# A change to a kernel

A Trainium2 kernel in raw Bass. Each change is traced through the code before it is run; then its result is given, and at the end why.

## The inputs

From the reference program:

~~~python
D_MODEL = 1024
BATCH = 1
SEQ = 512
DEPTH = 1
HEAD_DIM = 64
DSA_HEADS = 8
DSA_LATENT = 128
IDX_HEADS = 8
IDX_DIM = 32
DSA_TOPK_MAX = 256
NSA_HEADS = 8
NSA_KV_HEADS = 2
NSA_GROUP = NSA_HEADS // NSA_KV_HEADS
CMP_LEN = 32
CMP_STRIDE = 16
CMP_HIDDEN = 128
SLC_LEN = 64
SLC_TOPN = 16
WINDOW = 512
FORCE_BONUS = 1e6
Q_BLOCK = 128
D_FF = 4 * D_MODEL
RMS_EPS = 1e-6
NEG_INF = -1e30
WIDTH_A = DSA_HEADS * HEAD_DIM
WIDTH_B = NSA_HEADS * HEAD_DIM
NSA_KV_W = NSA_KV_HEADS * HEAD_DIM
COL_SIZES = (WIDTH_A, DSA_LATENT, IDX_HEADS * IDX_DIM, IDX_DIM, IDX_HEADS,
             WIDTH_B, 6 * NSA_KV_W, 3 * NSA_HEADS, 2 * D_MODEL)
D_IN = WIDTH_A + DSA_LATENT + IDX_HEADS * IDX_DIM + IDX_DIM + IDX_HEADS + WIDTH_B + 6 * NSA_KV_W + 3 * NSA_HEADS + 2 * D_MODEL
kernel_name = "hybrid_dsa_nsa_gated_block"
_drawn_inputs = setup_inputs
def setup_inputs(seed: int = 0) -> dict:
    key = jax.random.key(seed)
    ks = jax.random.split(key, 24)
    f32 = jnp.float32
    L, dh = DEPTH, HEAD_DIM
    def nrm(k, shape, scale):
        return jax.random.normal(k, shape, f32) * scale
    def gain(k, n):
        return 1.0 + 0.05 * jax.random.normal(k, (DEPTH, n), f32)
    return {
        "x": nrm(ks[0], (BATCH, SEQ, D_MODEL), 1.0),
        "g_mix": gain(ks[1], D_MODEL),
        "w_in": nrm(ks[2], (L, D_MODEL, D_IN), D_MODEL ** -0.5),
        "g_q_a": gain(ks[3], dh),
        "g_k_a": gain(ks[4], dh),
        "g_lat_a": gain(ks[5], DSA_LATENT),
        "w_uk_a": nrm(ks[6], (L, DSA_LATENT, dh), DSA_LATENT ** -0.5),
        "w_uv_a": nrm(ks[7], (L, DSA_LATENT, dh), DSA_LATENT ** -0.5),
        "g_q_b": gain(ks[8], dh),
        "g_kc_b": gain(ks[9], dh),
        "g_ks_b": gain(ks[10], dh),
        "g_kw_b": gain(ks[11], dh),
        "pe_cmp_b": nrm(ks[12], (L, CMP_LEN, dh), 0.1),
        "phi_k1_b": nrm(ks[13], (L, CMP_LEN * dh, CMP_HIDDEN), (CMP_LEN * dh) ** -0.5),
        "phi_k2_b": nrm(ks[14], (L, CMP_HIDDEN, dh), CMP_HIDDEN ** -0.5),
        "phi_v1_b": nrm(ks[15], (L, CMP_LEN * dh, CMP_HIDDEN), (CMP_LEN * dh) ** -0.5),
        "phi_v2_b": nrm(ks[16], (L, CMP_HIDDEN, dh), CMP_HIDDEN ** -0.5),
        "w_up_a": nrm(ks[17], (L, WIDTH_A, D_MODEL), WIDTH_A ** -0.5),
        "w_up_b": nrm(ks[18], (L, WIDTH_B, D_MODEL), WIDTH_B ** -0.5),
        "w_out": nrm(ks[19], (L, D_MODEL, D_MODEL), D_MODEL ** -0.5),
        "g_mlp": gain(ks[20], D_MODEL),
        "w_ff1": nrm(ks[21], (L, D_MODEL, D_FF), D_MODEL ** -0.5),
        "w_ff2": nrm(ks[22], (L, D_FF, D_MODEL), D_FF ** -0.5),
    }
def setup_inputs(seed=0):
    import zlib
    import numpy as np
    out = dict(_drawn_inputs(seed))
    spreads = {}
    factors = {'g_q_a': 5.941,
     'g_k_a': 7.701,
     'g_lat_a': 3.301,
     'g_q_b': 8.0,
     'g_kc_b': 23.464,
     'g_ks_b': 8.0,
     'g_kw_b': 8.0,
     'pe_cmp_b': 3.113}
    for name, (base, spread) in spreads.items():
        noise = np.random.default_rng([zlib.crc32(name.encode()), seed]).standard_normal(out[name].shape)
        drawn = base * np.exp(spread * noise) if base else spread * noise
        out[name] = __import__('jax').numpy.asarray(drawn.astype(out[name].dtype))
    for name, factor in factors.items():
        out[name] = (out[name] * factor).astype(out[name].dtype)
    return out
~~~

## The kernel

This version passes the check below. Parts that the changes do not touch are left out, as marked.

~~~python
from contextlib import ExitStack
import concourse.bass as bass
from concourse import mybir
F32 = mybir.dt.float32
F32R = mybir.dt.float32r
ALU = mybir.AluOpType
ACT = mybir.ActivationFunctionType
AX = mybir.AxisListType
P = 128
BANK = 512
SLC_LEN, SLC_TOPN, WINDOW, TOPK_MAX = 64, 16, 512, 256
CMP_LEN, CMP_STRIDE = 32, 16
EPS = 1e-6
MASKED = 1e33
FUTURE = -3.0e38
TAKEN = -3.4e38
S, D, DH, LAT = 512, 1024, 64, 128
H, KH, IH, ID = 8, 2, 8, 32
G = H // KH
WA = WB = H * DH
KVW = KH * DH
FF, HID = 4 * D, 128
TT, KT = S // P, D // P
Q_A = 0
IDX = WA
Q_B = IDX + LAT + IH * ID + ID + IH
KV = Q_B + WB
GATE_M = KV + 6 * KVW + 3 * H
C_IDX, C_KV1, C_QB, C_KV2 = range(4)
PROJ = [(IDX, Q_B - IDX), (KV, 3 * KVW), (Q_B, WB), (KV + 3 * KVW, 3 * KVW + 3 * H)]
SLOT = 1024
SLOTS = 4
AHEAD = SLOTS - 1
PARTS = 2
# ... lines 35 to 38 left out
    def gates(m):
        return [("w_in", 0, KT, GATE_M + m * D + i * P, P) for i in range(KT)]
# ... lines 41 to 50 left out
R_GMIX, R_GMLP, R_LAT = 0, KT, 2 * KT
R_QA, R_KA, R_QB, R_KS, R_KW, R_KC = range(2 * KT + 1, 2 * KT + 7)
R_PE = 2 * KT + 7
R_PX = R_PE + CMP_LEN // 2
NG = R_PX + CMP_LEN // 2
FILL = ([0, 2, 1, 5, 3, 2, 3, 4], [3, 2, 2, 5, 0, 1, 1, 3], [0, 3, 0, 0, 1, 2, 1, 2], [2, 1, 5, 0, 1, 2, 0, 3],
# ... lines 57 to 59 left out
TOPK_ROUNDS = ([0, 1, 0, 0, 0, 1, 1, 0], [1, 2, 2, 3, 0, 1, 1, 0], [0, 2, 1, 0, 0, 0, 0, 0],
# ... lines 61 to 63 left out
TAIL = 1
CMP_AT = 20
QA_PLACES = 52, 53, 55, 56, 60, 62, 64, 68
OB_PLACES, OA_PLACES = (70, 80, 81, 82), (85, 95, 96)
WARM = 17
GELU_IN, GELU_CUBE = 0.7978845608028654, 0.044715
class Banks:
    def __init__(self):
        self.uses = [0] * 8
        self.at = {}
    def use(self, key, bank):
        self.uses[bank] += 1
        self.at[key] = (bank, self.uses[bank])
    def __getitem__(self, key):
        return self.at[key]
def hybrid_layer(nc, xT, x, panels_w, gains_w, small_w, phi1_w, out):
    NCMP = (S - CMP_LEN) // CMP_STRIDE + 1
    CP = NCMP + 1
    TOPK = min(TOPK_MAX, S // 4)
# ... lines 83 to 88 left out
    first = {}
# ... lines 90 to 92 left out
    NFF = FF // P
    tiles = []
    p = 4 * len(PROJ)
    def gate_tiles(m, p):
        tiles.extend(("gate", m, i, p + i, KT, 0) for i in range(KT))
        return p + KT
# ... lines 99 to 109 left out
    SLC, WIN, DSA = range(3)
    units = [(br, tt, h) for br in (SLC, WIN, DSA) for tt in range(TT) for h in range(H)]
    NU = len(units)
    T_LAG, PV_LAG = 3, 4
    PROBS = T_LAG + 1
    TAKEN_AT = H + PV_LAG
    RELUS = 4
    pool_panels = range(4 * len(PROJ) + 1, tiles[tile_at["up", 0, 0]][3])
    script = []
    def step(*what):
        script.append(what)
    atoms = [(t, k) for t, tile in enumerate(tiles) for k in range(tile[4])]
    UP_A_ATOM = min(i for i, (t, _) in enumerate(atoms) if t == tile_at[("up", 0, 0)])
# ... lines 123 to 126 left out
    def split_until(p):
        nonlocal next_split
        while next_split <= p:
            parts.extend((next_split, i) for i in range(PARTS))
            next_split += 1
    split_until(SPLIT0 + 1)
    def round_next():
        step("round", *parts[0])
        half_split.append(parts.pop(0))
# ... lines 136 to 138 left out
    def at_unit(u, *what, at=late):
        at.setdefault(u, []).append(what)
# ... lines 141 to 143 left out
    for tt in range(TT):
# ... lines 145 to 151 left out
    QA_ORDER = [(0, 0), (1, 0), (2, 0), (0, 1), (3, 0), (1, 1), (2, 1), (3, 1)]
    for (tt, half), u in zip(QA_ORDER, QA_PLACES):
# ... lines 154 to 158 left out
        for tt, u in enumerate(places):
# ... lines 160 to 189 left out
    SIGMOID_B = 2 * TT * H + 2
# ... lines 191 to 193 left out
        br, tt = min(u // (TT * H), 2), u // H % TT
# ... lines 195 to 238 left out
    while parts or half_split:
        if half_split:
            step("split", *half_split.pop(0))
        if parts:
            round_next()
    assert next_split == OUT0 + AHEAD
    FF1_BANKS = 6
    B_SS, B_RBC = 6, 7
    Y_ORDER = [6, 7, 4, 5, 0, 1, 2, 3]
    bank = Banks()
    def use_set(prefix, s, count=4):
        for i in range(count):
            bank.use((*prefix, i), 4 * s + i % 4)
    use_set(("proj", C_IDX), 0)
    use_set(("proj", C_KV1), 1)
    INDEX_HALVES = [(tt, half) for tt in range(1, TT) for half in range(2)]
# ... lines 255 to 258 left out
    INDEX_UNITS = [(tt, h) for tt in range(1, TT) for h in range(IH)]
# ... lines 260 to 265 left out
    rings = {"S": (0, 1), "O": (2, 3), "PT": (4, 5), "tile": (6, 7)}
    turn = dict.fromkeys(rings, 0)
    def use_ring(ring, key):
        bank.use(key, rings[ring][turn[ring] % 2])
        turn[ring] += 1
# ... lines 271 to 277 left out
            use_ring("PT", ("PT", a[0]))
        elif kind == "pv" and a[0] % 2 == 0:
            use_ring("O", ("O", a[0] // 2))
        elif kind == "tile" and a[1] == 0:
            use_ring("tile", ("tile", a[0]))
    for i in range(KT):
        bank.use(("out", i), i % 6)
    for f in range(NFF):
        bank.use(("ff1", f), (f + 2) % FF1_BANKS)
    bank.use("ss", B_SS)
    bank.use("rbc2", B_RBC)
    for b in range(8):
        bank.use(("y", b), b)
    rounded = ["ki"] + INDEX_HALVES + ["ksT", "ksT", "kaT"]
    rounded += [("qbT", tt, half) for tt in range(TT) for half in range(2) for _ in range(2)]
    rounded += [(kind, *a) for kind, *a in script if kind in ("kcT", "kwT", "qaT")
                for _ in range(1 if kind == "kcT" else 2)]
    QA_TURN = {(half, tt): n for n, (tt, half) in enumerate(QA_ORDER)}
    ROUNDED = {key: i + 1 for i, key in enumerate(rounded)}
    QUERIES = {key: n for n, key in enumerate(key for key in dict.fromkeys(rounded) if key[0] in ("qbT", "qaT"))}
# ... lines 298 to 313 left out
    with ExitStack() as ctx:
        def sem(name):
            return ctx.enter_context(nc.semaphore(name))
        psum = ctx.enter_context(nc.psum_tensor("psum", [P, 8, BANK], F32))
        base = (nc.sbuf_base + 511) // 512 * 512
        names = set()
        def place(name, shape, at, dt=F32):
            assert name not in names
            names.add(name)
            return nc.alloc_sbuf_tensor_at(name, shape, dt, offset=base + at)
        K = 1024
# ... lines 325 to 330 left out
        def place_small(name, shape, dt=F32):
            nonlocal small
            n = 4
            for d in shape[1:]:
                n *= d
            t = place(name, shape, small, dt)
            small += (n + 31) // 32 * 32
            return t
        ident = place_small("ident", [P, P])
        ones = place_small("ones", [P, 2])
        spare = place_small("spare", [P, 2])
        gains = place_small("gains", [P, NG])
        dist = place_small("dist", [P, S])
        rstd_bc = place_small("rstd_bc", [P, S])
        q_scale = place_small("q_scale", [P, H])
        cmp_scale = place_small("cmp_scale", [P, H * CP])
        cmp_valid = place_small("cmp_valid", [P, TT, CP])
        cmp_mask = place_small("cmp_mask", [P, TT, CP])
        neg_half = place_small("neg_half", [P, H * TT])
        xss = place_small("xss", [P, TT])
        xvar = place_small("xvar", [P, 2 * TT])
        xrstd = place_small("xrstd", [P, 2 * TT])
        NORMS = {}
        at = 0
# ... lines 355 to 377 left out
        Z = small + 4 * K
# ... lines 379 to 395 left out
        def two_parts(name, at, apart, n):
            back = 28 if at < 28 else 47
            view = place(name, [P, 2, apart * K // 4], Z + (at - back) * K, F32R)
            return view[:, :, back * K // 4:back * K // 4 + n]
# ... lines 400 to 431 left out
        mT_lo = [place(f"mT_lo{i}", [P, S], Z + k * K, F32R) for i, k in enumerate((0, 2, 4, 6, 8, 10, 16, 18))]
        act = place("act", [P, NFF, S], Z)
        a_lo = place("a_lo", [P, NFF, S], Z, F32R)
        a_hi = place("a_hi", [P, SLOTS, S], Z + 64 * K, F32R)
        sq2 = place("sq2", [P, 2, S], Z + 112 * K)
        sq2_sum = place("sq2_sum", [P, S], Z + 116 * K)
        assert base + Z + 126 * K <= nc.sbuf_usable_end
        bank_full = [sem(f"bank_full{b}") for b in range(8)]
        bank_drained = [sem(f"bank_drained{b}") for b in range(8)]
        stage_loaded = [sem(f"stage_loaded{i}") for i in range(SLOTS)]
        first_loaded = [sem(f"first_loaded{k}") for k in range(KT)]
        hi_done = sem("hi_done")
        split_done = sem("split_done")
# ... lines 445 to 453 left out
        consts = sem("consts")
# ... lines 455 to 484 left out
        cmp_exp = sem("cmp_exp")
        cmp_p = sem("cmp_p")
        m_hi_done = sem("m_hi_done")
        m_lo_done = sem("m_lo_done")
        x2_squared = sem("x2_squared")
        x2_added = sem("x2_added")
        x2_rstd = sem("x2_rstd")
        act_done = sem("act_done")
        a_hi_done = sem("a_hi_done")
        a_lo_done = sem("a_lo_done")
        y_done = sem("y_done")
        dve_chain = sem("dve_chain")
        pool_chain = sem("pool_chain")
        act_chain = sem("act_chain")
        def chained(eng, semaphore):
            count = [0]
            def link(ins):
                count[0] += 1
                ins.then_inc(semaphore, 1)
                eng.wait_ge(semaphore, count[0])
            return link
        def wait_full(eng, key):
            b, n = bank[key]
            eng.wait_ge(bank_full[b], n)
            return psum[:, b, :]
        def wait_drained(eng, key):
            b, n = bank[key]
            eng.wait_ge(bank_drained[b], n)
        def drained(ins, key):
            ins.then_inc(bank_drained[bank[key][0]], 1)
        def wait_released(eng, p):
            kind, what = released[p]
            if kind == "used":
                eng.wait_ge(panel_used, what)
            else:
                wait_full(eng, what)
        def wait_pv(eng, n):
            if n % 2:
                wait_full(eng, ("O", n // 2))
            else:
                eng.wait_ge(pv_done, n // 2 + 1)
        def probT_of(u):
            _, tt, h = units[u]
            place, j0 = probT_place(u // G)
            return probT[:, place, j0:j0 + tt + 1, h % G % 2 * 2 + h % G // 2, :]
        def probT_place(n):
            tt = n // 2 % TT
            return (tt, n % 2 * 2) if tt <= 1 else (n % 2, 0)
        def wait_probT_free(eng, u):
            n = u // G
            before = n - (2, 3, 3, 4, 3, 2, 2, 2)[n % 8]
            if before >= 0:
                wait_pv(eng, before)
        def panel_part(p, part):
            n = size[p]
            if part is None:
                return slice(0, n), PARTS
            return slice(part * n // PARTS, (part + 1) * n // PARTS), 1
        def drains_probT(u):
            return "vector" if units[u][0] == DSA and u % 2 else "scalar"
        def wait_split(eng, p):
            if p in pool_panels:
                eng.wait_ge(pool_split_done, PARTS * (p - pool_panels[0] + 1))
            else:
                eng.wait_ge(split_done, PARTS * (p + 1 - (len(pool_panels) if p > pool_panels[-1] else 0)))
        def out_tile(m, tt):
            return (o_b[:, tt, :, :], tt) if m else (o_a[:, tt % 2, :, :], TT + tt)
        def gate_order(t):
            _, m, i = tiles[t][:3]
            return i if m else KT + i
# ... lines 555 to 557 left out
        def _(sp):
            def load_panel(p):
                if p >= SLOTS:
                    wait_released(sp, p - SLOTS)
                src = panels_w[start_of[p]:start_of[p] + P * size[p]].rearrange("(q n) -> q n", q=P)
                sp.dma_start(stage[:, p % SLOTS, 0:size[p]], src).then_inc(stage_loaded[p % SLOTS], 16)
            def load_xT(k):
                sp.dma_start(xT_in[:, k, :], xT[k * P:(k + 1) * P, :]).then_inc(xT_loaded[k], 16)
            half = size[0] // 2
            for k in range(KT):
                load_xT(k)
                p, part = divmod(k, 2)
                src = panels_w[start_of[p]:start_of[p] + P * size[p]].rearrange("(q n) -> q n", q=P)
                cols = slice(part * half, (part + 1) * half)
                sp.dma_start(stage[:, p, cols], src[:, cols]).then_inc(first_loaded[k], 16)
            for tt in range(TT):
                sp.dma_start(x_in[:, tt, :], x[tt * P:(tt + 1) * P, :]).then_inc(x_loaded[tt], 16)
            sp.dma_start(smalls[:, :, :], small_w.rearrange("p (a d) -> p a d", a=4)).then_inc(small_loaded, 16)
            for p in range(4, 8):
                load_panel(p)
            for i in range(2):
                sp.dma_start(phi1[i][:, :, :], phi1_w[i].rearrange("p (j h) -> p j h", h=HID)).then_inc(phi1_loaded, 16)
            for p in range(8, OUT0 + SLOTS):
                load_panel(p)
            sp.wait_ge(oT_lo_done, 2 * TT)
            sp.dma_start(x2T[:, :, :], xT.rearrange("(k p) t -> p k t", p=P)).then_inc(x_reloaded, 16)
            for p in range(OUT0 + SLOTS, len(panels)):
                load_panel(p)
            for i, b in enumerate(Y_ORDER):
                sp.wait_ge(y_done, i + 1)
                sp.dma_start(out[b * P:(b + 1) * P, :], x2T[:, b, :]).then_inc(stored, 16)
            sp.wait_ge(stored, 16 * 8)
        CONSTS_ALL = 3 + 1 + 2 * H + 3 + 1
        @block.gpsimd
        def _(pool):
            link = chained(pool, pool_chain)
            link(nc.gpsimd.memset(ident[:, :], 0.0))
            nc.gpsimd.affine_select(out=ident[:, :], in_=ident[:, :], compare_op=ALU.not_equal, fill=1.0, base=0,
                                    pattern=[[-1, P]], channel_multiplier=1).then_inc(consts, 1)
            nc.gpsimd.memset(neg_half[:, :], -0.5).then_inc(consts, 1)
            nc.gpsimd.memset(ones[:, :], 1.0).then_inc(consts, 1)
            pool.wait_ge(consts, 3)
            link(nc.gpsimd.iota(dist[:, :], pattern=[[-1, S]], base=S - P, channel_multiplier=1,
                                allow_small_or_imprecise_dtypes=True))
            nc.gpsimd.affine_select(out=dist[:, S - P:S], in_=dist[:, S - P:S], compare_op=ALU.is_ge, fill=MASKED,
                                    base=0, pattern=[[-1, P]], channel_multiplier=1).then_inc(consts, 1)
            for h in range(H):
                nc.gpsimd.memset(q_scale[:, h:h + 1], -float(2 ** (h + 1)) * DH ** -0.5).then_inc(consts, 1)
                nc.gpsimd.memset(cmp_scale[:, h * CP:(h + 1) * CP], -float(2.0 ** -(h + 1))).then_inc(consts, 1)
            for t in (gel_k[:, :, :], gel_v[:, :, :, :], vc_diag[:, :, :, :]):
                nc.gpsimd.memset(t, 0.0).then_inc(consts, 1)
            link(nc.gpsimd.memset(cmp_valid[:, :, :], 1.0))
            link(nc.gpsimd.affine_select(out=cmp_valid[:, :, :], in_=cmp_valid[:, :, :], compare_op=ALU.is_ge,
                                         fill=0.0, base=1 - CMP_LEN, pattern=[[P, TT], [-CMP_STRIDE, CP]],
                                         channel_multiplier=1))
            nc.gpsimd.tensor_scalar(cmp_mask[:, :, :], cmp_valid[:, :, :], -1.0, 1e30, ALU.add, ALU.mult)\
                .then_inc(consts, 1)
            for tt in range(TT):
                pool.wait_ge(x_squared, tt + 1)
                link(nc.gpsimd.tensor_scalar(xvar[:, tt:tt + 1], xss[:, tt:tt + 1], 1.0 / D, EPS, ALU.mult, ALU.add))
                nc.gpsimd.tensor_tensor(xrstd[:, tt:tt + 1], xvar[:, tt:tt + 1], neg_half[:, 0:1], ALU.pow)\
                    .then_inc(x_rstd, 1)
            def rstd(name):
                i, cols = NORMS[name]
                rows = CP * KH if name == "kc" else P
                n = cols.stop - cols.start
                pool.wait_ge(norm_summed, i)
                nc.gpsimd.tensor_tensor(nrstd[0:rows, cols], nvar[0:rows, cols], neg_half[0:rows, 0:n], ALU.pow)\
                    .then_inc(norm_rstd, 1)
            def scale_q(name, dst, q, heads, done):
                i, cols = NORMS[name]
                r = nrstd[:, cols]
                pool.wait_ge(norm_rstd, i)
                link(nc.gpsimd.tensor_tensor(r, r, q_scale[:, heads], ALU.mult))
                n = heads.stop - heads.start
                q3 = q.rearrange("p (h d) -> p h d", d=DH)
                nc.gpsimd.tensor_tensor(dst, q3, r[:, :, None].to_broadcast([P, n, DH]), ALU.mult)\
                    .then_inc(done, 1)
            pool.wait_ge(consts, CONSTS_ALL)
            rstd("c")
            rstd("ks")
            rstd("ka")
            for tt in range(1, TT):
                pool.wait_ge(index_added, IH * tt)
                diag = score[:, score_at[tt] + tt * P:score_at[tt] + (tt + 1) * P]
                nc.gpsimd.affine_select(out=diag, in_=diag, compare_op=ALU.is_ge, fill=FUTURE, base=0,
                                        pattern=[[-1, P]], channel_multiplier=1).then_inc(score_masked, 1)
            for tt in range(TT):
                rstd(f"qb{tt}")
                i, cols = NORMS[f"qb{tt}"]
                pool.wait_ge(norm_rstd, i)
                nc.gpsimd.tensor_tensor(nrstd[:, cols], nrstd[:, cols], q_scale[:, :], ALU.mult).then_inc(qb_scaled, 1)
            wait_drained(pool, "rbc")
            for kind, *a in script:
                if kind == "kw_sum":
# ... lines 653 to 657 left out
                elif kind == "qa_scale":
                    half, tt = a
                    n = QA_TURN[half, tt]
                    if n >= 2:
                        wait_full(pool, ("qaT", *QA_ORDER[n - 2]))
                    else:
                        wait_full(pool, ("cmpPT", TT - 1))
                    scale_q(f"qa{half}{tt}", qa_n[:, n % 2, :, :], p_q[:, tt, half * 2 * P:(half + 1) * 2 * P],
                            slice(half * G, (half + 1) * G), qa_scaled)
                elif kind == "inv":
                    ti, = a
                    br, tt, _ = units[ti * H]
                    pool.wait_ge(inv_done, ti + 1)
                    if ti:
                        wait_drained(pool, ("O", ti - 1))
                    inv = row_inv[:, ti * H:(ti + 1) * H, None].to_broadcast([P, H, DH])
                    dst = fac[:, :, :].rearrange("p k (a d) -> p (k a) d", d=DH)
                    if br == DSA:
                        nc.gpsimd.tensor_copy(dst, inv).then_inc(fac_spread, 1)
                    else:
                        nc.gpsimd.tensor_tensor(dst, inv, gates[:, tt, :, 1 + br, None].to_broadcast([P, H, DH]),
                                                ALU.mult).then_inc(fac_spread, 1)
                elif kind == "split" and a[0] in pool_panels:
                    p, part = a
                    cols, _ = panel_part(p, part)
                    pool.wait_ge(hi_done, PARTS * p + part + 1)
                    nc.gpsimd.tensor_tensor(w_lo[:, p % SLOTS, cols], stage[:, p % SLOTS, cols],
                                            w_hi[:, p % SLOTS, cols].bitcast(F32), ALU.subtract)\
                        .then_inc(pool_split_done, 1)
                elif kind == "tile" and tiles[a[0]][0] == "gate" and a[1] == KT - 1:
                    _, m, i = tiles[a[0]][:3]
                    wait_drained(pool, ("tile", a[0]))
                    gi = merge[m][i][:, :]
                    nc.gpsimd.tensor_tensor(gi, gi, rstd_bc[:, :], ALU.mult).then_inc(gate_scaled, 1)
            for i in range(KT):
                pool.wait_ge(x2_squared, i + 1)
                if i:
                    pool.wait_ge(x2_added, i)
                    nc.gpsimd.tensor_tensor(sq2_sum[:, :], sq2_sum[:, :], sq2[:, i % 2, :], ALU.add)\
                        .then_inc(x2_added, 1)
                else:
                    nc.gpsimd.tensor_copy(sq2_sum[:, :], sq2[:, 0, :]).then_inc(x2_added, 1)
            wait_drained(pool, "ss")
            nc.gpsimd.tensor_tensor(xrstd[:, TT:2 * TT], xvar[:, TT:2 * TT], neg_half[:, 0:TT], ALU.pow)\
                .then_inc(x2_rstd, 1)
        @block.scalar
        def _(se):
            link = chained(se, act_chain)
            def copy(dst, src, scale=1.0):
                return nc.scalar.activation(dst, src, ACT.Copy, scale=scale)
            def round_panel(p, part=None):
                if p < SLOTS:
                    se.wait_ge(first_loaded[PARTS * p + part], 16)
                else:
                    se.wait_ge(stage_loaded[p % SLOTS], 16 * (p // SLOTS))
                cols, count = panel_part(p, part)
                copy(w_hi[:, p % SLOTS, cols], stage[:, p % SLOTS, cols]).then_inc(hi_done, count)
            def squares(name, src, dst):
                i, _ = NORMS[name]
                if i >= 2:
                    se.wait_ge(norm_summed, i - 1)
                nc.scalar.activation(dst, src, ACT.Square).then_inc(norm_squared, 1)
            def drain_rows(key, dst, n, tt):
                ps = wait_full(se, key)
                drained(copy(dst, ps[:, 0:n], xrstd[:, tt:tt + 1]), key)
            def drain_proj(c, dst):
                for tt in range(TT):
                    drain_rows(("proj", c, tt), dst[:, tt, :], PROJ[c][1], tt)
            def drain_T(key, dst, gain=None):
                ps = wait_full(se, key)
                scale = 1.0 if gain is None else gains[:, gain:gain + 1]
                drained(copy(dst, ps[:, 0:dst.shape[1]], scale), key)
            se.dma_start(gains[:, :], gains_w).then_inc(gains_loaded, 16)
            se.wait_ge(consts, 3)
            copy(spare[:, :], ones[:, :])
            def round_x(k):
                se.wait_ge(xT_loaded[k], 16)
                copy(hT_hi[:, k, :], xT_in[:, k, :], gains[:, R_GMIX + k:R_GMIX + k + 1]).then_inc(h_hi_done, 1)
            se.wait_ge(gains_loaded, 16)
            for k in range(KT):
                round_x(k)
# ... lines 739 to 748 left out
            for tt in range(TT):
                if tt:
                    ps = wait_full(se, ("proj", C_IDX, tt))[:, LAT + ID + IH:PROJ[C_IDX][1]]
                    copy(qi_dup[:, tt - 1, :, :, :], ps.rearrange("p (h d) -> p h d", h=IH)[:, :, None, :]
                         .to_broadcast([P, IH, G, ID]), xrstd[:, tt:tt + 1]).then_inc(qi_drained, 1)
                drain_rows(("proj", C_IDX, tt), p_idx[:, tt, :], LAT + ID + IH, tt)
            for tt in range(TT):
                wait_drained(se, ("proj", C_IDX, tt))
            squares("c", p_idx[:, :, 0:LAT], square[:, 0:TT * LAT].rearrange("p (t n) -> p t n", t=TT))
            ki = p_idx[:, :, LAT:LAT + ID]
            copy(ki_dup[:, :, :, :], ki[:, :, None, :].to_broadcast([P, TT, G, ID])).then_inc(ev["ki_dup"], 1)
            round_panel(6)
            round_panel(7)
            def round_T(key, dst, gain=None, bank_key=None):
                ps = wait_full(se, bank_key or key)
                if len(dst.shape) == 3:
                    ps = ps[:, 0:dst.shape[1] * P].rearrange("p (k t) -> p k t", t=P)
                else:
                    ps = ps[:, 0:dst.shape[1]]
                scale = 1.0 if gain is None else gains[:, gain:gain + 1]
                copy(dst, ps, scale).then_inc(high_done, 1)
            def round_keys(key, dst, gain):
                ps = wait_full(se, key)
                for g in range(KH):
                    rows = slice(g * DH, (g + 1) * DH)
                    copy(dst[rows, g, :], ps[rows], gains[rows, gain:gain + 1]).then_inc(high_done, 1)
            def dup_keys(n, key, hi, lo):
                se.wait_ge(high_done, ROUNDED[key])
                se.wait_ge(group_low, n + 1)
                wait_drained(se, key)
                for part in (hi, lo):
                    for g in range(KH):
                        copy(part[(1 - g) * DH:(2 - g) * DH, g, :], part[g * DH:(g + 1) * DH, g, :].bitcast(F32))\
                            .then_inc(keys_duped, 1)
            def round_qi(tt, half):
                round_T((tt, half), qi_st[:, half * G:(half + 1) * G, (tt - 1) * P:tt * P],
                        bank_key=("T_idx", (tt, half)))
# ... lines 786 to 797 left out
            def relu_unit(u):
                tt, h = INDEX_UNITS[u]
                w = (tt + 1) * P
                ps = wait_full(se, ("index", u))
                if u >= RELUS:
                    se.wait_ge(index_added, u - RELUS + 1)
                drained(nc.scalar.activation(relu[:, u % RELUS, 0:w], ps[:, 0:w], ACT.Relu), ("index", u))
# ... lines 805 to 837 left out
            def drain_tok(key, dst, tt):
                n = dst.shape[1]
                ps = wait_full(se, key)[:, 0:n * P].rearrange("p (k t) -> p k t", k=n)
                drained(copy(dst[:, :, tt * P:(tt + 1) * P], ps), key)
            def round_q(name, tt, half, gain):
                ps = wait_full(se, (name, tt, half))[:, 0:2 * P].rearrange("p (k t) -> p k t", t=P)
                for odd in range(2):
                    rows = slice(odd * DH, (odd + 1) * DH)
                    copy(q_st[half][rows, odd::2, tt * P:(tt + 1) * P], ps[rows], gains[rows, gain:gain + 1])\
                        .then_inc(high_done, 1)
# ... lines 848 to 851 left out
            for kind, *a in script:
# ... lines 853 to 878 left out
                elif kind == "oT_hi":
# ... lines 880 to 886 left out
                    wait_drained(se, ("O", TT * (1 if m else 2) + tt))
                    copy(oT_hi[m][:, :, tt * P:(tt + 1) * P], src).then_inc(oT_hi_done, 1)
                elif kind == "kc_sq":
                    wait_drained(se, ("kc",))
# ... lines 891 to 897 left out
                elif kind == "kcT":
                    ps = wait_full(se, ("kcT",))[:, 0:KH * CP].rearrange("p (g c) -> p g c", g=KH)
                    copy(kc_st[:, :, 0, :], ps, gains[:, R_KC:R_KC + 1]).then_inc(high_done, 1)
                elif kind == "kw_copy":
                    dup_keys(1, ("kwT",), kw_hi, kw_lo)
# ... lines 903 to 912 left out
                elif kind == "tile":
# ... lines 914 to 923 left out
                    elif k == nk - 1 and m == 0:
                        se.wait_ge(mixed, i + 1)
                        copy(mT_hi[:, i, :], merge[0][i][:, :]).then_inc(m_hi_done, 1)
            for i in range(KT):
                wait_drained(se, ("out", i))
                copy(hT_hi[:, i, :], x2T[:, i, :], gains[:, R_GMLP + i:R_GMLP + i + 1]).then_inc(h_hi_done, 1)
                if i >= 2:
                    se.wait_ge(x2_added, i - 1)
                nc.scalar.activation(sq2[:, i % 2, :], x2T[:, i, :], ACT.Square).then_inc(x2_squared, 1)
                round_panel(OUT0 + AHEAD + i)
            def square_u(f):
                wait_drained(se, ("ff1", f))
                nc.scalar.activation(act[:, f, :], act[:, f, :], ACT.Square).then_inc(act_done, 1)
            def round_act(q):
                se.wait_ge(act_done, q + 1)
                if q >= SLOTS:
                    wait_released(se, FF2 + q - SLOTS)
                copy(a_hi[:, q % SLOTS, :], act[:, q, :]).then_inc(a_hi_done, 1)
            for f in range(NFF):
                round_panel(FF1 + AHEAD + f)
                if f == 2:
                    ps = wait_full(se, "rbc2")
                    drained(copy(rstd_bc[:, :], ps), "rbc2")
                    square_u(0)
                if f >= 2:
                    square_u(f - 1)
                if f >= NFF - AHEAD:
                    round_act(f - (NFF - AHEAD))
            square_u(NFF - 1)
            for q in range(AHEAD, NFF):
                if FF2 + q < len(panels):
                    round_panel(FF2 + q)
                round_act(q)
        @block.vector
        def _(ve):
            link = chained(ve, dve_chain)
            tt_op = nc.vector.tensor_tensor
            def split_panel(p, part=None):
                cols, count = panel_part(p, part)
                ve.wait_ge(hi_done, PARTS * (p + 1) if part is None else PARTS * p + part + 1)
                tt_op(w_lo[:, p % SLOTS, cols], stage[:, p % SLOTS, cols], w_hi[:, p % SLOTS, cols].bitcast(F32),
                      ALU.subtract)\
                    .then_inc(split_done, count)
            def norm_sum(name, n, squared):
                i, cols = NORMS[name]
                rows = squared.shape[0]
                ve.wait_ge(norm_squared, i)
                link(nc.vector.tensor_reduce(nss[0:rows, cols], squared.rearrange("p (a n) -> p a n", n=n),
                                             AX.X, ALU.add))
                nc.vector.tensor_scalar(nvar[0:rows, cols], nss[0:rows, cols], 1.0 / n, EPS, ALU.mult, ALU.add)\
                    .then_inc(norm_summed, 1)
            def rstd_of(name):
                i, cols = NORMS[name]
                ve.wait_ge(norm_rstd, i)
                return nrstd[0:CP * KH if name == "kc" else P, cols]
            def split_x(k):
                ve.wait_ge(h_hi_done, k + 1)
                nc.vector.scalar_tensor_tensor(out=hT_lo[:, k, :], in0=xT_in[:, k, :],
                                               scalar=gains[:, R_GMIX + k:R_GMIX + k + 1],
                                               in1=hT_hi[:, k, :].bitcast(F32), op0=ALU.mult, op1=ALU.subtract)\
                    .then_inc(h_lo_done, 1)
# ... lines 985 to 992 left out
            c = p_idx[:, :, 0:LAT]
            tt_op(c, c, r[:, :, None].to_broadcast([P, TT, LAT]), ALU.mult).then_inc(ev["cn"], 1)
            link(nc.vector.tensor_scalar(wi[:, :, :], p_idx[:, :, LAT + ID:],
                                         float(IH ** -0.5 * ID ** -0.5), None, ALU.mult))
            split_panel(6)
            split_panel(7)
            def low_T(key, hi, dst, gain=None, bank_key=None, rows=slice(0, P)):
                ps = wait_full(ve, bank_key or key)[rows]
                ve.wait_ge(high_done, ROUNDED[key])
                hi, dst = hi[rows], dst[rows]
                if len(dst.shape) == 3:
                    ps = ps[:, 0:dst.shape[1] * P].rearrange("p (k t) -> p k t", t=P)
                else:
                    ps = ps[:, 0:dst.shape[1]]
                if gain is None:
                    return tt_op(dst, ps, hi.bitcast(F32), ALU.subtract)
                return nc.vector.scalar_tensor_tensor(out=dst, in0=ps, scalar=gains[rows, gain:gain + 1],
                                                      in1=hi.bitcast(F32), op0=ALU.mult, op1=ALU.subtract)
            def low_qi(tt, half):
                q = qi_st[:, half * G:(half + 1) * G, (tt - 1) * P:tt * P]
                drained(low_T((tt, half), q, q, bank_key=("T_idx", (tt, half)), rows=slice(P // 2, P)),
                        ("T_idx", (tt, half)))
            def scale_keys(name, dst, src):
                r = rstd_of(name)
                r = r.rearrange("p (t g) -> p t g", g=KH)[:, :, :, None].to_broadcast([P, TT, KH, DH])
                src = src.rearrange("p t (g d) -> p t g d", g=KH)
                tt_op(dst[:, :, :, :], src, r, ALU.mult).then_inc(ev[name + "_n"], 1)
            def low_keys(key, hi, dst, gain):
                ps = wait_full(ve, key)
                ve.wait_ge(high_done, ROUNDED[key])
                for g in range(KH):
                    rows = slice(g * DH, (g + 1) * DH)
                    ins = nc.vector.scalar_tensor_tensor(out=dst[rows, g, :], in0=ps[rows], scalar=gains[rows, gain:gain + 1],
                                                         in1=hi[rows, g, :].bitcast(F32), op0=ALU.mult, op1=ALU.subtract)
                    if g == 0:
                        ins.then_inc(group_low, 1)
                    else:
                        drained(ins, key)
# ... lines 1031 to 1040 left out
            def add_unit(u):
                tt, h = INDEX_UNITS[u]
                w = (tt + 1) * P
                dst = score[:, score_at[tt]:score_at[tt] + w]
                wait_drained(ve, ("index", u))
                if h == 0:
                    ins = nc.vector.tensor_scalar(dst, relu[:, u % RELUS, 0:w], wi[:, tt, h:h + 1], None, ALU.mult)
                else:
                    ve.wait_ge(index_added, u)
                    ins = nc.vector.scalar_tensor_tensor(out=dst, in0=relu[:, u % RELUS, 0:w], scalar=wi[:, tt, h:h + 1],
                                                         in1=dst, op0=ALU.mult, op1=ALU.add)
                ins.then_inc(index_added, 1)
# ... lines 1053 to 1126 left out
            def split_merged(i):
                ve.wait_ge(m_hi_done, i + 1)
                tt_op(mT_lo[i][:, :], merge[0][i][:, :], mT_hi[:, i, :].bitcast(F32), ALU.subtract).then_inc(m_lo_done, 1)
            cs3 = cmp_sum[:, :].rearrange("p (t h) -> p t h", h=H)
            ve.wait_ge(score_masked, TT - 1)
            for kind, *a in script:
# ... lines 1133 to 1202 left out
                elif kind == "cmp_soft":
# ... lines 1204 to 1212 left out
                    link(nc.vector.tensor_reduce(m, e, AX.X, ALU.max))
                    tt_op(e, e, m[:, :, None].to_broadcast([P, H, CP]), ALU.subtract).then_inc(cmp_soft_in, 1)
                elif kind == "cmp_norm":
                    tt, = a
# ... lines 1217 to 1222 left out
                    link(tt_op(e, e, cmp_valid[:, tt, None, :].to_broadcast([P, H, CP]), ALU.mult))
                    tt_op(e, e, cs[:, :, None].to_broadcast([P, H, CP]), ALU.mult).then_inc(cmp_p, 1)
                elif kind == "cmp_add":
                    tt, = a
# ... lines 1227 to 1230 left out
                elif kind == "inv":
                    ti, = a
                    ve.wait_ge(exp_done, (ti + 1) * H)
                    heads = slice(ti * H, (ti + 1) * H)
                    nc.vector.reciprocal(row_inv[:, heads], row_sum[:, heads]).then_inc(inv_done, 1)
                elif kind == "close":
                    ti, = a
# ... lines 1238 to 1260 left out
                elif kind == "mix":
# ... lines 1262 to 1268 left out
                    if m == 0:
                        tt_op(gi, gi, merge[1][i][:, :], ALU.add).then_inc(mixed, 1)
                        if i:
                            split_merged(i - 1)
# ... lines 1273 to 1280 left out
                ve.wait_ge(h_hi_done, KT + i + 1)
                nc.vector.scalar_tensor_tensor(out=hT_lo[:, i, :], in0=x2T[:, i, :],
                                               scalar=gains[:, R_GMLP + i:R_GMLP + i + 1],
                                               in1=hT_hi[:, i, :].bitcast(F32), op0=ALU.mult, op1=ALU.subtract)\
                    .then_inc(h_lo_done, 1)
            split_panel(OUT0 + AHEAD + KT - 1)
            def drain_u(f):
                ps = wait_full(ve, ("ff1", f))
                drained(nc.vector.scalar_tensor_tensor(out=act[:, f, :], in0=ps, scalar=0.0, in1=rstd_bc[:, :],
                                                       op0=ALU.max, op1=ALU.mult), ("ff1", f))
            def split_act(q):
                ve.wait_ge(a_hi_done, q + 1)
                tt_op(a_lo[:, q, :], act[:, q, :], a_hi[:, q % SLOTS, :].bitcast(F32), ALU.subtract)\
                    .then_inc(a_lo_done, 1)
            for f in range(NFF):
                split_panel(FF1 + AHEAD + f)
                if f == 0:
                    ps = wait_full(ve, "ss")
                    drained(nc.vector.tensor_scalar(xvar[:, TT:2 * TT], ps[:, 0:2 * TT:2], 1.0 / D, EPS,
                                                    ALU.mult, ALU.add), "ss")
                if f == 2:
                    wait_drained(ve, "rbc2")
                    drain_u(0)
                if f >= 2:
                    drain_u(f - 1)
                if f >= NFF - AHEAD:
                    split_act(f - (NFF - AHEAD))
            drain_u(NFF - 1)
            for q in range(AHEAD, NFF):
                if FF2 + q < len(panels):
                    split_panel(FF2 + q)
                split_act(q)
            for b in Y_ORDER:
                ps = wait_full(ve, ("y", b))
                tt_op(x2T[:, b, :], x2T[:, b, :], ps, ALU.add).then_inc(y_done, 1)
        @block.tensor
        def _(te):
            mm = nc.tensor.matmul
            def open_bank(key):
                b, n = bank[key]
                if n >= 2:
                    te.wait_ge(bank_drained[b], n - 1)
                return psum[:, b, :]
            def full(ins, key):
                ins.then_inc(bank_full[bank[key][0]], 1)
            def product(dst, a_h, a_l, b_h, b_l, start, stop):
                mm(dst, a_h, b_h, start=start, stop=False)
                mm(dst, a_h, b_l, start=False, stop=False)
                return mm(dst, a_l, b_h, start=False, stop=stop)
            def transposes(key, blocks):
                dst = open_bank(key)
                for i, src in enumerate(blocks):
                    rows, cols = src.shape
                    last = nc.tensor.transpose(dst[0:cols, i * rows:(i + 1) * rows], src, ident[0:rows, 0:rows])
                full(last, key)
            def index_unit(u):
                tt, h = INDEX_UNITS[u]
                w = (tt + 1) * P
                dst = open_bank(("index", u))
                full(mm(dst[:, 0:w], qi_st[:, h, (tt - 1) * P:tt * P], ki_st[:, 0:w], start=True, stop=True),
                     ("index", u))
# ... lines 1342 to 1354 left out
            def proj(c, i, first_unit=None):
# ... lines 1356 to 1378 left out
                if i < 3:
                    last.then_inc(panel_used, 1)
            te.wait_ge(consts, 3)
            for i in range(WARM):
                nc.tensor.transpose(psum[:, 7, i % 4 * P:(i % 4 + 1) * P], ident[:, :], ident[:, :])
# ... lines 1384 to 1392 left out
            def turn_qi(tt, half):
                te.wait_ge(qi_drained, tt)
                transposes(("T_idx", (tt, half)), [qi_dup[:, tt - 1, h, :, :].rearrange("p r d -> p (r d)")
                                                   for h in range(half * G, (half + 1) * G)])
# ... lines 1397 to 1578 left out
            def in_turns(n):
                half = KT // 2
                return [(0, 0), (1, 0), (0, half), (1, half)] + [(i, k) for i in range(2, n) for k in (0, half)]
# ... lines 1582 to 1594 left out
            for f, k0 in in_turns(NFF):
# ... lines 1596 to 1602 left out
                        te.wait_ge(h_lo_done, KT + k + 1)
                    last = product(dst, w_hi[:, slot, cols], w_lo[:, slot, cols], hT_hi[:, k, :], hT_lo[:, k, :],
                                   start=k == 0, stop=k == KT - 1)
                if k0:
                    full(last, ("ff1", f))
                if f == 1 and k0:
                    te.wait_ge(x2_added, KT)
                    dst = open_bank("ss")
                    for tt in range(TT):
                        last = mm(dst[:, 2 * tt:2 * tt + 2], sq2_sum[:, tt * P:(tt + 1) * P], ones[:, :],
                                  start=True, stop=True)
                    full(last, "ss")
                if f == 2 and k0:
                    te.wait_ge(x2_rstd, 1)
                    transposes("rbc2", [xrstd[:, TT + tt:TT + tt + 1].to_broadcast([P, P]) for tt in range(TT)])
            for q in range(NFF):
                slot = (FF2 + q) % SLOTS
                wait_split(te, FF2 + q)
                te.wait_ge(a_lo_done, q + 1)
                for b in Y_ORDER:
                    dst = open_bank(("y", b)) if q == 0 else psum[:, b, :]
# ... lines 1624 to 1628 left out
                if q < NFF - 1:
                    last.then_inc(panel_used, 1)
def kernel(**inputs):
    import numpy as np
# ... lines 1633 to 1637 left out
    for name, k0, k, c0, n in panel_list():
# ... lines 1639 to 1643 left out
    def twice(name):
        return np.concatenate([w[name][0], w[name][0]])[:, None]
# ... lines 1646 to 1656 left out
    args = [nc.dram_tensor(n, a.shape, mybir.dt.from_np(a.dtype), kind="ExternalInput").ap()
            for n, a in arrays.items()]
    out = nc.dram_tensor("out_xT", (D, S), mybir.dt.float32, kind="ExternalOutput").ap()
# ... lines 1660 to 1663 left out
~~~

## The check

Each version is built for the chip and then run in the instruction-level simulator with its race detector on. The run must end, and the outputs must be finite and agree with the reference within bounds. A version can fail by a data race, a semaphore race, a deadlock, NaN or inf, wrong values, a read of memory that it has not written, or a refusal by the build. The simulator fills memory that was never written with NaN and refuses most reads of bytes that still belong to an earlier tile. The race detector takes semaphore waits and drains, with what follows from them, as order. Queue order serves between TensorE's matmuls and transposes, except in the row-tile case below; on another engine it does not order a compute instruction's write after an earlier compute instruction's read, whatever the distance. It also counts as data races, when nothing orders them, two engines on one PSUM bank and 32-partition quadrant, reads included; two matmuls from different row tiles of one tiling mode into one bank and quadrant; and two Pool instructions in which different Q7 cores both read or both write the same 16 partitions, the cores being counted from each operand's start partition. A wait on an engine's compute instruction covers its earlier compute instructions. Most reads of SBUF or PSUM bytes last written under another tensor's name are refused, padding included.

## Change 1, to the kernel above

~~~diff
--- before.py
+++ after.py
@@ -242,8 +242,8 @@
         if parts:
             round_next()
     assert next_split == OUT0 + AHEAD
-    FF1_BANKS = 6
-    B_SS, B_RBC = 6, 7
+    FF1_BANKS = 7
+    B_SS = 7
     Y_ORDER = [6, 7, 4, 5, 0, 1, 2, 3]
     bank = Banks()
     def use_set(prefix, s, count=4):
@@ -281,11 +281,10 @@
         elif kind == "tile" and a[1] == 0:
             use_ring("tile", ("tile", a[0]))
     for i in range(KT):
-        bank.use(("out", i), i % 6)
+        bank.use(("out", i), i % FF1_BANKS)
     for f in range(NFF):
-        bank.use(("ff1", f), (f + 2) % FF1_BANKS)
+        bank.use(("ff1", f), (f + KT) % FF1_BANKS)
     bank.use("ss", B_SS)
-    bank.use("rbc2", B_RBC)
     for b in range(8):
         bank.use(("y", b), b)
     rounded = ["ki"] + INDEX_HALVES + ["ksT", "ksT", "kaT"]
@@ -337,7 +336,7 @@
             small += (n + 31) // 32 * 32
             return t
         ident = place_small("ident", [P, P])
-        ones = place_small("ones", [P, 2])
+        ones = place_small("ones", [P, 2], F32R)
         spare = place_small("spare", [P, 2])
         gains = place_small("gains", [P, NG])
         dist = place_small("dist", [P, S])
@@ -435,6 +434,7 @@
         a_hi = place("a_hi", [P, SLOTS, S], Z + 64 * K, F32R)
         sq2 = place("sq2", [P, 2, S], Z + 112 * K)
         sq2_sum = place("sq2_sum", [P, S], Z + 116 * K)
+        ss_st = place("ss_st", [P, 2, S], Z + 118 * K, F32R)
         assert base + Z + 126 * K <= nc.sbuf_usable_end
         bank_full = [sem(f"bank_full{b}") for b in range(8)]
         bank_drained = [sem(f"bank_drained{b}") for b in range(8)]
@@ -488,8 +488,9 @@
         m_lo_done = sem("m_lo_done")
         x2_squared = sem("x2_squared")
         x2_added = sem("x2_added")
-        x2_rstd = sem("x2_rstd")
         act_done = sem("act_done")
+        ss_hi_done = sem("ss_hi_done")
+        ss_lo_done = sem("ss_lo_done")
         a_hi_done = sem("a_hi_done")
         a_lo_done = sem("a_lo_done")
         y_done = sem("y_done")
@@ -595,7 +596,7 @@
             nc.gpsimd.affine_select(out=ident[:, :], in_=ident[:, :], compare_op=ALU.not_equal, fill=1.0, base=0,
                                     pattern=[[-1, P]], channel_multiplier=1).then_inc(consts, 1)
             nc.gpsimd.memset(neg_half[:, :], -0.5).then_inc(consts, 1)
-            nc.gpsimd.memset(ones[:, :], 1.0).then_inc(consts, 1)
+            nc.gpsimd.memset(ones[:, :].bitcast(F32), 1.0).then_inc(consts, 1)
             pool.wait_ge(consts, 3)
             link(nc.gpsimd.iota(dist[:, :], pattern=[[-1, S]], base=S - P, channel_multiplier=1,
                                 allow_small_or_imprecise_dtypes=True))
@@ -697,9 +698,6 @@
                         .then_inc(x2_added, 1)
                 else:
                     nc.gpsimd.tensor_copy(sq2_sum[:, :], sq2[:, 0, :]).then_inc(x2_added, 1)
-            wait_drained(pool, "ss")
-            nc.gpsimd.tensor_tensor(xrstd[:, TT:2 * TT], xvar[:, TT:2 * TT], neg_half[:, 0:TT], ALU.pow)\
-                .then_inc(x2_rstd, 1)
         @block.scalar
         def _(se):
             link = chained(se, act_chain)
@@ -729,7 +727,7 @@
                 drained(copy(dst, ps[:, 0:dst.shape[1]], scale), key)
             se.dma_start(gains[:, :], gains_w).then_inc(gains_loaded, 16)
             se.wait_ge(consts, 3)
-            copy(spare[:, :], ones[:, :])
+            copy(spare[:, :], ones[:, :].bitcast(F32))
             def round_x(k):
                 se.wait_ge(xT_loaded[k], 16)
                 copy(hT_hi[:, k, :], xT_in[:, k, :], gains[:, R_GMIX + k:R_GMIX + k + 1]).then_inc(h_hi_done, 1)
@@ -931,9 +929,6 @@
                     se.wait_ge(x2_added, i - 1)
                 nc.scalar.activation(sq2[:, i % 2, :], x2T[:, i, :], ACT.Square).then_inc(x2_squared, 1)
                 round_panel(OUT0 + AHEAD + i)
-            def square_u(f):
-                wait_drained(se, ("ff1", f))
-                nc.scalar.activation(act[:, f, :], act[:, f, :], ACT.Square).then_inc(act_done, 1)
             def round_act(q):
                 se.wait_ge(act_done, q + 1)
                 if q >= SLOTS:
@@ -941,15 +936,11 @@
                 copy(a_hi[:, q % SLOTS, :], act[:, q, :]).then_inc(a_hi_done, 1)
             for f in range(NFF):
                 round_panel(FF1 + AHEAD + f)
-                if f == 2:
-                    ps = wait_full(se, "rbc2")
-                    drained(copy(rstd_bc[:, :], ps), "rbc2")
-                    square_u(0)
-                if f >= 2:
-                    square_u(f - 1)
+                if f == 0:
+                    se.wait_ge(x2_added, KT)
+                    copy(ss_st[:, 0, :], sq2_sum[:, :]).then_inc(ss_hi_done, 1)
                 if f >= NFF - AHEAD:
                     round_act(f - (NFF - AHEAD))
-            square_u(NFF - 1)
             for q in range(AHEAD, NFF):
                 if FF2 + q < len(panels):
                     round_panel(FF2 + q)
@@ -1286,8 +1277,11 @@
             split_panel(OUT0 + AHEAD + KT - 1)
             def drain_u(f):
                 ps = wait_full(ve, ("ff1", f))
-                drained(nc.vector.scalar_tensor_tensor(out=act[:, f, :], in0=ps, scalar=0.0, in1=rstd_bc[:, :],
+                drained(nc.vector.scalar_tensor_tensor(out=act[:, f, :], in0=ps, scalar=0.0, in1=ps,
                                                        op0=ALU.max, op1=ALU.mult), ("ff1", f))
+            def scale_act(q):
+                wait_drained(ve, ("ff1", q))
+                tt_op(act[:, q, :], act[:, q, :], rstd_bc[:, :], ALU.mult).then_inc(act_done, 1)
             def split_act(q):
                 ve.wait_ge(a_hi_done, q + 1)
                 tt_op(a_lo[:, q, :], act[:, q, :], a_hi[:, q % SLOTS, :].bitcast(F32), ALU.subtract)\
@@ -1295,21 +1289,24 @@
             for f in range(NFF):
                 split_panel(FF1 + AHEAD + f)
                 if f == 0:
+                    ve.wait_ge(ss_hi_done, 1)
+                    tt_op(ss_st[:, 1, :], sq2_sum[:, :], ss_st[:, 0, :].bitcast(F32), ALU.subtract).then_inc(ss_lo_done, 1)
+                drain_u(f)
+                if f == 2:
                     ps = wait_full(ve, "ss")
-                    drained(nc.vector.tensor_scalar(xvar[:, TT:2 * TT], ps[:, 0:2 * TT:2], 1.0 / D, EPS,
-                                                    ALU.mult, ALU.add), "ss")
-                if f == 2:
-                    wait_drained(ve, "rbc2")
-                    drain_u(0)
-                if f >= 2:
-                    drain_u(f - 1)
+                    drained(nc.vector.tensor_scalar(rstd_bc[:, :], ps, 1.0 / D, EPS, ALU.mult, ALU.add), "ss")
+                    wait_drained(ve, "ss")
+                    link(nc.vector.reciprocal(rstd_bc[:, :], rstd_bc[:, :]))
                 if f >= NFF - AHEAD:
-                    split_act(f - (NFF - AHEAD))
-            drain_u(NFF - 1)
+                    scale_act(f - (NFF - AHEAD))
+                if f >= NFF - AHEAD + 1:
+                    split_act(f - (NFF - AHEAD) - 1)
             for q in range(AHEAD, NFF):
+                scale_act(q)
+                split_act(q - 1)
                 if FF2 + q < len(panels):
                     split_panel(FF2 + q)
-                split_act(q)
+            split_act(NFF - 1)
             for b in Y_ORDER:
                 ps = wait_full(ve, ("y", b))
                 tt_op(x2T[:, b, :], x2T[:, b, :], ps, ALU.add).then_inc(y_done, 1)
@@ -1606,15 +1603,11 @@
                 if k0:
                     full(last, ("ff1", f))
                 if f == 1 and k0:
-                    te.wait_ge(x2_added, KT)
+                    te.wait_ge(ss_lo_done, 1)
                     dst = open_bank("ss")
-                    for tt in range(TT):
-                        last = mm(dst[:, 2 * tt:2 * tt + 2], sq2_sum[:, tt * P:(tt + 1) * P], ones[:, :],
-                                  start=True, stop=True)
+                    for i in range(2):
+                        last = mm(dst, ones[:, 0:1].to_broadcast([P, P]), ss_st[:, i, :], start=i == 0, stop=i == 1)
                     full(last, "ss")
-                if f == 2 and k0:
-                    te.wait_ge(x2_rstd, 1)
-                    transposes("rbc2", [xrstd[:, TT + tt:TT + tt + 1].to_broadcast([P, P]) for tt in range(TT)])
             for q in range(NFF):
                 slot = (FF2 + q) % SLOTS
                 wait_split(te, FF2 + q)
~~~

### Trace

1. The hunks in order.
 - `FF1_BANKS` goes from 6 to 7, `B_RBC` goes, `B_SS` goes from 6 to 7.
 - `out` goes to bank `i % 7`, `ff1` to `(f + KT) % 7`, and `rbc2` is gone.
 - `ones` becomes F32R, and its memset and the `spare` copy use F32 views.
 - `ss_st` [128, 2, 512] F32R is new at Z + 118 K.
 - `x2_rstd` goes; `ss_hi_done` and `ss_lo_done` come.
 - Pool loses its last `pow`.
 - ScalarE loses `square_u` and the `rbc2` copy, and gains a rounding copy of `sq2_sum`.
 - VectorE: `drain_u` takes `ps` twice, `scale_act` is new, `rstd_bc` is made by a scale-add and a reciprocal, and `split_act` runs one trip later.
 - TensorE: two F32R matmuls make the sum, and the transposes go.

2. Banks. `out` 0..7 takes banks 0..6, then 0. `ff1` 0 takes (0+8)%7 = 1, `ff1` 5 takes 6, `ff1` 6 takes 0, `ff1` 7 takes 1. Does bank 6 or 7 clash with the earlier ring? `rings["tile"]` used banks 6 and 7 before, and `open_bank` waits for `bank_drained[b]` at `n - 1`, counted in the order of `use`. `out` 6 therefore waits for the last tile's drain in bank 6, and `ss` for the one in bank 7. `y` comes last in every bank. The counts stay consistent, since one `full` and one `drained` follow each use.

3. The sum. `copy(ss_st[:, 0, :], sq2_sum[:, :])` follows `se.wait_ge(x2_added, KT)`, so all 8 Pool steps are done. VectorE waits `ss_hi_done` 1 and writes part 1; TensorE waits `ss_lo_done` 1. Does that wait also cover part 0? It does, because the VectorE instruction itself followed `ss_hi_done`. The stationary operand is [128, 128] of ones, the moving operand [128, 512], and the output 512 fp32 values, exactly one bank. Each output row is the column sum, so `rstd_bc` gets the full [128, 512] without transposes. `start` at i = 0 and `stop` at i = 1 form one group.

4. Memory of `ss_st`. `sq2_sum` covers 116 K to 118 K, `ss_st` 118 K to 122 K, below the asserted 126 K. Both parts are written under that name before being read. The earlier occupants of those bytes are among lines left out, so their last readers cannot be checked.

5. `ones`. Pool writes 1.0 through `bitcast(F32)` on the same tensor name, and TensorE waits `consts` 3 early on. The value needs no rounding. Whether the builder wants an F32R writer for an F32R operand is not something the Trainium skill says.

6. Reciprocal. `rstd_bc` receives ss/D + EPS, then `wait_drained(ve, "ss")` orders it before the reciprocal, whose `link` waits before later VectorE reads. Algebra: relu(z·r)² = relu(z)·z·r², and r² = 1/(ss/D + EPS). The removed `pow` and squares are thus replaced correctly in mathematics.

7. Could the new order block? VectorE trip 0 runs `split_panel(FF1 + 3)`, waits `ss_hi_done`, then drains unit 0. TensorE runs (0,0), (1,0), (0,4), (1,4), then the sum. ScalarE at f = 0 waits only for Pool's additions, whose squares it issued earlier. VectorE at f = 2 waits for `ss`, already issued by TensorE before finishing unit 2. No cycle appears.

8. Tail. With NFF = 32, f = 29 runs `scale_act(0)`; f = 30 runs `scale_act(1)`, `split_act(0)`; f = 31 runs `scale_act(2)`, `split_act(1)`. Then q = 3 runs `scale_act(3)`, `split_act(2)`, and so on to `split_act(31)` after the loop. ScalarE's `round_act(q)` waits `act_done` q + 1, which arrives before `split_act(q)` waits `a_hi_done` q + 1. For q = 4, `round_act(4)` waits for the release of panel FF2; TensorE needs `a_lo_done` 1 there, already given by `split_act(0)`. For q = 31 the release needed is panel FF2 + 27, whose `a_lo` came from `split_act(27)` at trip 28. It runs through. `scale_act(q)` has `wait_drained` for unit q, so its in-place read of `act` is ordered after `drain_u(q)`.

9. `drain_u`. The line is `scalar_tensor_tensor(out=act[:, f, :], in0=ps, scalar=0.0, in1=ps, ...)`, with `ps = psum[:, b, :]` from `wait_full`. Are two PSUM tensor inputs legal for VectorE? Before, `in1` was `rstd_bc` in SBUF, so this is a new operand form. The Trainium skill's PSUM page states that a VectorE instruction may take at most one tensor input from PSUM, and that with two the chip reads the second as zeros. The exceptions are pointer scalars and the match instruction pairs; 0.0 is an immediate and this is not a match pair. Both inputs naming the same bytes is not an exception either.

10. What follows from step 9. All 32 calls have this form, so no schedule avoids it. A builder that enforces the operand rule refuses the first one. If it went through with the chip's behaviour, relu(z)·0 would leave `act` at zero, the feed-forward product would vanish, and finite wrong values would come out. If the simulator simply computed the product, the algebra of step 6 would hold.

11. Weighing. Banks, semaphores, slot rotation and the reordered tail close on printed lines. The certain fault is the pair of PSUM inputs in `drain_u`, a breach of an operand rule known at build time. A refusal at the build is forecast first; wrong values are the second possibility, and a pass only if neither build nor simulator holds to the rule.

Verdict before the run: the build refuses it (chance of passing: 23 in 100).

### Result

The version was refused by the build.

~~~text
AssertionError: scalar_tensor_tensor: in0 and in1 cannot both be in PSUM; an instruction reads at most one non-scalar input from PSUM (copy one to SBUF first)
  line 1653, in kernel: hybrid_layer(nc, *args, out)
  line 948, in hybrid_layer: @block.vector
  line 1294, in _: drain_u(f)
  line 1280, in drain_u: drained(nc.vector.scalar_tensor_tensor(out=act[:, f, :], in0=ps, scalar=0.0, in1=ps,
~~~

## Trying a fix

Step 9 found it: `in0` and `in1` both in PSUM, refused at line 1280 inside `drain_u`, called from line 1294. The repair must keep relu(z)·z while each instruction reads `ps` once. Clamping into `act` first, then multiplying by `ps` before the drain, does that.

~~~diff
--- before.py
+++ after.py
@@ -1278,6 +1278,6 @@
             def drain_u(f):
                 ps = wait_full(ve, ("ff1", f))
-                drained(nc.vector.scalar_tensor_tensor(out=act[:, f, :], in0=ps, scalar=0.0, in1=ps,
-                                                       op0=ALU.max, op1=ALU.mult), ("ff1", f))
+                link(nc.vector.tensor_scalar(act[:, f, :], ps, 0.0, None, ALU.max))
+                drained(tt_op(act[:, f, :], act[:, f, :], ps, ALU.mult), ("ff1", f))
             def scale_act(q):
                 wait_drained(ve, ("ff1", q))
~~~

Each of the two instructions has one PSUM input, and `link` orders the first write of `act` before its read. The bank still gets one drain per unit, after its last reader, so the counts stand and no space is added. The first refusal came before the TensorE block was built, so the F32R `ones`, broadcast with step 0 and filled through an F32 view, may still be refused. The earlier users of the bytes of `ss_st` are a smaller risk. Chance of passing: 76 in 100.

The patched version passed the check.

The run confirms the forecast: the build accepts `drain_u` in two instructions, and the later parts of the change, the F32R `ones` and `ss_st` among them, pass with it; the patched version was not run on a chip. The patch cures the fault and keeps the whole change except the one-instruction drain: each of the 32 units now takes a second VectorE instruction and a `link` wait before its bank is released.

## Why change 1 failed

The deciding rule is that of the Trainium skill's PSUM page: a VectorE instruction takes at most one tensor input from PSUM. The builder asserts it, and two inputs that name the same bytes are still two.

Before the change `in1` was `rstd_bc[:, :]` in SBUF, so only `in0` came from PSUM. Moving that factor into `scale_act` freed the operand that `ps` then took.

On a chip. The build refuses this version, so no program exists and nothing reaches a chip.

The trace in hindsight. Step 9 decided it: it set the new `in1=ps` beside the old `rstd_bc` operand and applied the limit, with immediates exempt. Step 10 left open whether the builder enforces it; the message settles that it does, at the first call.

Recounted: `ff1` 0 in bank 1, 5 in 6, 6 in 0, 7 in 1; `ss_st` ends at 122 K; `split_act(0)` falls at f = 30; the release for q = 31 is panel FF2 + 27. All agree with the code. Three clauses are too wide, without effect on the verdict. Step 2 gives each use a `drained`, but the `y` uses, last in their banks, are closed by `y_done` instead. Step 7 says that ScalarE at `f` = 0 waits only for Pool's additions, but `round_panel` there also waits for `stage_loaded`. Step 11 says that the slot rotation closes on printed lines, but the table `released`, by which slots and `a_hi` places are freed, is filled in lines left out.

Step 4 left open the earlier occupants of the `ss_st` bytes, and step 5 the F32 fill of `ones`. The patched version keeps both, together with the sum and the order that step 7 follows, and the check accepts them.

To carry over. When a change replaces an SBUF operand of a VectorE two-input instruction with a PSUM view, count the tensor inputs from PSUM, pointer scalars and the inputs of the match instruction pairs not included: more than one is refused, even when both are the same view.
